# A change to a kernel

A Trainium2 kernel in raw Bass. Each change is traced through the code before it is run; then its result is given, and at the end why.

## The inputs

From the reference program:

~~~python
D_MODEL = 1024
BATCH = 1
SEQ = 256
DEPTH = 1
DEC_BATCH = 1
DEC_SEQ = 1024
PAST_LEN = 128
N_ATT_HEADS = 16
N_KV_GROUPS = 4
ATT_HEAD_DIM = D_MODEL // N_ATT_HEADS
ATT_WIDTH = N_ATT_HEADS * ATT_HEAD_DIM
KV_WIDTH = N_KV_GROUPS * ATT_HEAD_DIM
WINDOW = 128
BLOCK = 128
N_MLSTM_HEADS = 4
MLSTM_WIDTH = D_MODEL
MLSTM_HEAD_DIM = MLSTM_WIDTH // N_MLSTM_HEADS
CHUNK = 128
FORGET_BIAS = 3.0
D_FF = 2816
CONV_WIDTH = 3
EPS = 1e-6
SPLIT_SIZES = (ATT_WIDTH, KV_WIDTH, KV_WIDTH,
               MLSTM_WIDTH, MLSTM_WIDTH, MLSTM_WIDTH, MLSTM_WIDTH,
               2 * N_MLSTM_HEADS, 2 * N_MLSTM_HEADS, 2 * D_MODEL)
IN_WIDTH = int(sum(SPLIT_SIZES))
SPLIT_POINTS = tuple(int(c) for c in np.cumsum(SPLIT_SIZES)[:-1])
kernel_name = "hybrid_bidir_mlstm_swa_encoder"
F32 = jnp.float32
_drawn_inputs = setup_inputs
def setup_inputs(seed: int = 0) -> dict:
    key = jax.random.key(seed)
    ks = jax.random.split(key, 20)
    nrm = lambda k, shape, s: jax.random.normal(k, shape, F32) * s
    gain = lambda k, n: 1.0 + nrm(k, (DEPTH, n), 0.05)
    return {
        "x_prompt": nrm(ks[0], (BATCH, SEQ, D_MODEL), 1.0),
        "x_sample": nrm(ks[1], (DEC_BATCH, DEC_SEQ, D_MODEL), 1.0),
        "pre_mix_norm": gain(ks[2], D_MODEL),
        "w_in": nrm(ks[3], (DEPTH, D_MODEL, IN_WIDTH), D_MODEL ** -0.5),
        "b_in": nrm(ks[4], (DEPTH, IN_WIDTH), 0.02),
        "attn_sink": nrm(ks[5], (DEPTH, N_ATT_HEADS), 0.5),
        "mlstm_norm": gain(ks[6], MLSTM_WIDTH),
        "w_att_branch": nrm(ks[7], (DEPTH, ATT_WIDTH, D_MODEL), ATT_WIDTH ** -0.5),
        "w_mlstm_branch": nrm(ks[8], (DEPTH, MLSTM_WIDTH, D_MODEL), MLSTM_WIDTH ** -0.5),
        "w_out": nrm(ks[9], (DEPTH, D_MODEL, D_MODEL), D_MODEL ** -0.5),
        "post_mix_norm": gain(ks[10], D_MODEL),
        "pre_ffn_norm": gain(ks[11], D_MODEL),
        "w_ffn_up": nrm(ks[12], (DEPTH, D_MODEL, 2 * D_FF), D_MODEL ** -0.5),
        "ffn_conv_w": nrm(ks[13], (DEPTH, CONV_WIDTH, D_FF), CONV_WIDTH ** -0.5),
        "ffn_conv_b": nrm(ks[14], (DEPTH, D_FF), 0.02),
        "w_ffn_down": nrm(ks[15], (DEPTH, D_FF, D_MODEL), D_FF ** -0.5),
        "post_ffn_norm": gain(ks[16], D_MODEL),
    }
def setup_inputs(seed=0):
    import zlib
    import numpy as np
    out = dict(_drawn_inputs(seed))
    spreads = {}
    factors = {'attn_sink': 7.523, 'ffn_conv_b': 4.97}
    for name, (base, spread) in spreads.items():
        noise = np.random.default_rng([zlib.crc32(name.encode()), seed]).standard_normal(out[name].shape)
        drawn = base * np.exp(spread * noise) if base else spread * noise
        out[name] = __import__('jax').numpy.asarray(drawn.astype(out[name].dtype))
    for name, factor in factors.items():
        out[name] = (out[name] * factor).astype(out[name].dtype)
    return out
~~~

## The kernel

This version passes the check below. Parts that the changes do not touch are left out, as marked.

~~~python
import numpy as np
import concourse.bass as bass
from concourse import mybir
F32 = mybir.dt.float32
F32R = mybir.dt.float32r
ALU = mybir.AluOpType
ACT = mybir.ActivationFunctionType
AX = mybir.AxisListType
P = 128
D = 1024
KT = D // P
SEQ_A, SEQ_B = 256, 1024
T = SEQ_A + SEQ_B
NB = T // P
NB_A = SEQ_A // P
HEADS = 4
DH = 256
HD = 64
QPG = 4
FF = 2816
FT = FF // P
# ... lines 22 to 33 left out
U_B = 1 + HEADS * (M_UNITS + A_UNITS)
# ... lines 35 to 40 left out
FA = 16
# ... lines 42 to 44 left out
B_DOWNB = B_UPB + 2 * (FT - FA)
B_END = B_DOWNB + KT
S_AT = [3 * P * r for r in range(4)]
COLS_AT = 9
# ... lines 49 to 55 stand in the diff
def a_steps(h):
    return LAST_STEPS if h == HEADS - 1 else A_STEPS
def a_after(h):
# ... lines 59 to 69 left out
TURN_BANK = [6, 7, 5]
# ... lines 71 to 129 left out
    last = [("if", 0, 2)]
# ... lines 131 to 142 left out
    last = {}
# ... lines 144 to 148 left out
        last[bank] = (eng, count[eng])
    return out, count
GROUPS, GROUP_COUNT = group_tables()
def branch_last(p):
    return max(i for i, (u, _) in enumerate(BRANCH) if u == p % KT) + NBR * (p // KT)
def lin(f, h):
    if isinstance(h, int):
        return f(h)
    a, b = f(0), f(1)
    assert f(2) == 2 * b - a
    return h * (b - a) + a if b != a else a
def build(nc, w, xt, cols, bvo, sink, outs):
# ... lines 161 to 170 left out
    rows_d = nc.dram_tensor("rows_scratch", (4, 8, T), F32).ap()
# ... lines 172 to 174 left out
    def at(name, off, shape, dt=F32):
        return nc.alloc_sbuf_tensor_at(name, shape, dt, offset=base + off)
    unit_h = at("unit_h", 0, [P, SLOTS, KT, P], F32R)
    unit_l = at("unit_l", 20480, [P, SLOTS, KT, P], F32R)
    unit_raw = at("unit_raw", 20480, [P, SLOTS, KT, P])
    ht_h = at("ht_h", 40960, [P, KT, T], F32R)
# ... lines 181 to 212 stand in the diff
    o_ld = [at("o_ld_even", 205536, [P, 2, DH]), at("o_ld_odd", 207584, [P, 2, DH])]
    y_st = at("y_st", 209632, [P, 2, 2, P])
    small = at("small", 211680, [P, 64])
# ... lines 216 to 220 left out
    xs = at("xs", 143360, [P, KT, T])
    sq_x = at("sq_x", 81920, [P, KT, T])
# ... lines 223 to 260 left out
    ps = nc.alloc_psum_tensor("ps", [P, 8, 512], F32)
    def sem(name):
        return nc.alloc_semaphore(name)
# ... lines 264 to 281 left out
    ev_dve = sem("dense_evac_dve")
# ... lines 283 to 300 left out
    m_um = sem("m_rows_masked")
    m_x = sem("m_exp")
    m_sc = sem("m_scores_and_keys_turned")
# ... lines 304 to 310 stand in the diff
    m_c = [sem("m_state_fwd"), sem("m_state_bwd")]
    m_ol = [sem("m_o_loaded_even"), sem("m_o_loaded_odd")]
# ... lines 313 to 323 left out
    a_ql = sem("a_query_lo")
# ... lines 325 to 402 left out
    def bank_free(eng, key_of, h):
# ... lines 404 to 407 left out
        eng.wait_ge(s, lin(lambda k: GROUPS[key_of(k)][4][1], h))
# ... lines 409 to 417 left out
    def chunk_of(d, i):
        return i if d == 0 else NB - 1 - i
    def fresh(d, i):
        c = chunk_of(d, i)
        lo, hi = seq_of(c)
        return c == (lo if d == 0 else hi - 1)
    def updates(d, i):
        return i + 1 < NB and not fresh(d, i + 1)
    def updates_to(d, i):
# ... lines 427 to 432 stand in the diff
        return (6, 12)[i % 2]
    def tcol(q, d, h, c):
        return tokcol[:, q, bass.ds(h * NB + (d * HEADS * NB + c), 1)]
    ctx_block = nc.Block()
    with ctx_block as block:
        @block.sync
        def _(sp):
# ... lines 440 to 442 left out
            def load(unit_of, h):
                n1 = unit_of(1 if not isinstance(h, int) else h)
                slot = n1 % SLOTS
                if n1 >= SLOTS:
                    sp.wait_ge(d_done, lin(lambda k: GROUPS[LAST_GROUP[unit_of(k) - SLOTS]][0] + 1, h))
                sp.dma_start(unit_raw[:, slot], w[bass.ds(lin(unit_of, h), 1)]
                             .rearrange("o p (k c) -> (o p) k c", c=P)).then_inc(s_unit[slot], 16)
            def store_gate(k, h):
                for c, (a, b) in enumerate(CHUNKS):
                    pos = k * 3 + c
                    sp.wait_ge(ev_act, lin(lambda hh: GROUPS[("A", hh, pos)][3], h))
# ... lines 454 to 460 left out
            def m_loads(h, gates_h):
                for k in range(M_UNITS):
                    load(lambda hh, k=k: m_unit(hh + 1, k), h)
                    if k == 0:
                        store_gate(3, h)
# ... lines 466 to 471 stand in the diff
                for k in range(A_UNITS):
                    load(lambda hh, k=k: a_unit(hh, k), h)
# ... lines 474 to 488 left out
            sp.dma_start(bias_vo[:], bvo[0:1, :].to_broadcast([P, 2 * DH])).then_inc(s_bvo, 16)
            m_first[4]()
            m_first[5]()
            sp.wait_ge(ev_dve, GROUPS[("if", 0, 2)][3])
# ... lines 493 to 662 left out
        def _(pool):
# ... lines 664 to 675 left out
            def take(unit_of, h):
# ... lines 677 to 682 left out
                for k in range(0, KT, 2):
                    last = nc.gpsimd.tensor_tensor(unit_l[:, slot, k:k + 2], unit_raw[:, slot, k:k + 2],
# ... lines 685 to 692 left out
            def take_rest(n):
                slot = n % SLOTS
                pool.drain()
                for k in range(0, KT, 2):
                    last = nc.gpsimd.tensor_tensor(unit_l[:, slot, k:k + 2], unit_raw[:, slot, k:k + 2],
                                                   unit_h[:, slot, k:k + 2].bitcast(F32), ALU.subtract)
                last.then_inc(s_split, 1)
            def take_low(n):
                pool.wait_ge(s_wh, n)
                step = 2 if n < SLOTS else KT
                for k in range(0, KT, step):
                    last = nc.gpsimd.tensor_tensor(unit_l[:, n % SLOTS, k:k + step], unit_raw[:, n % SLOTS, k:k + step],
# ... lines 705 to 712 left out
            nc.gpsimd.tensor_tensor(unit_h[:, 0, :, low], unit_raw[:, 0, :, low], unit_h[:, 0, :, low].bitcast(F32),
                                    ALU.subtract).then_inc(s_split, 1)
            for n in range(1, 1 + M_UNITS):
                take_low(n)
            def mask_rows(i, h):
                pool.wait_ge(m_bw[i % 2], lin(lambda k: 16 * (5 * k + i // 2 + 1), h))
                nc.gpsimd.tensor_tensor(bw[:, i % 2, :, 0], bw[:, i % 2, :, 0], mask[:], ALU.add).then_inc(m_um, 1)
            def scale_queries(i, h):
                if i > 1:
                    pool.wait_ge(m_nd, lin(lambda k: NB * k + i, h))
                for d in range(2):
                    if not fresh(d, i):
                        c = chunk_of(d, i)
                        last = nc.gpsimd.tensor_tensor(qw[:, d], mq_t[:, :, c * P:(c + 1) * P],
# ... lines 727 to 761 stand in the diff
                        take(lambda k, u=A_TAKE.index(i) + 2: a_unit(k, u), h)
                if h == HEADS - 1:
                    take(lambda k: a_unit(k, A_UNITS - 1), h)
# ... lines 765 to 788 left out
            for p in range(B_UP0, B_END):
                pool.wait_ge(s_wh, high_of(p))
                slot = (U_B + p) % SLOTS
                for k in range(0, KT, 2):
                    last = nc.gpsimd.tensor_tensor(unit_l[:, slot, k:k + 2], unit_raw[:, slot, k:k + 2],
# ... lines 794 to 826 left out
        def halves_act(act):
# ... lines 828 to 906 left out
            for k in range(KT):
                act.wait_ge(s_used, used(B_DOWN0 + 3 * k + 2))
                unit_hi_b(act, B_DOWN0 + 3 * k + 4)
                dst = (cv, fs)[k % 2][:, 0:W0]
# ... lines 911 to 930 left out
            for k in range(KT):
                act.wait_ge(s_used, used(B_DOWNA + 2 * k + 1))
                dst = (cv, fs)[k % 2]
# ... lines 934 to 966 left out
        def _(act):
# ... lines 968 to 1003 left out
            def evac_m(g, h, shift=0):
                a, b = CHUNKS[g % 3]
                u = g // 3
                dst = (mq_t if u < 2 else mk_t)[:, u % 2, a:b]
# ... lines 1008 to 1066 left out
            def load_rows(i, h, shift=0):
                a, b = [(4 * d + h + shift) * NB + chunk_of(d, i) for d in range(2)]
                act.dma_start(bw[:, i % 2].rearrange("p d q t -> p d (q t)"),
                              uw_d.rearrange("(o n) q t -> o n (q t)", o=1)[:, a:b + 1:b - a]
                              .to_broadcast([P, 2, 2 * P])).then_inc(m_bw[i % 2], 16)
# ... lines 1072 to 1079 left out
            def evac_a(g, h):
                a, b = CHUNKS[g % 3]
                u = kinds(h)[g // 3]
                if u < 4:
                    if g >= 2:
                        act.wait_ge(s_gs[g % 2], lin(lambda k: 16 * (6 * k + g // 2), h))
                    evac(lambda k: ("A", k, g), h, g_st[:, g % 2, 0:b - a],
                         hc[:, HC_G + u:HC_G + u + 1]).then_inc(ev_act, 1)
                elif u < 6:
                    evac(lambda k: ("A", k, g), h, aq_t[:, u - 4, a:b], hc[:, HC_AQ + u - 4:HC_AQ + u - 3]
                         ).then_inc(ev_act, 1)
                else:
                    if g % 3 == 0:
                        act.wait_ge(m_nd, lin(lambda k: NB * (k + 1), h))
                    for r in range(2):
                        evac(lambda k: ("A", k, g), h, kk_t[r * HD:(r + 1) * HD, a:b],
                             hc[0:HD, HC_AKV:HC_AKV + 1], rows=slice(0, HD))
                    evac(lambda k: ("A", k, g), h, av_t[HD:P, a:b], hc[HD:P, HC_AKV:HC_AKV + 1],
                         rows=slice(HD, P)).then_inc(ev_act, 1)
# ... lines 1099 to 1105 left out
                     ).then_inc(ev_act, 1)
            def exponents(i, h):
                act.wait_ge(m_um, lin(lambda k: NB * k + i + 1, h))
# ... lines 1109 to 1117 stand in the diff
                nc.scalar.activation(mk_t.rearrange("p e (c t) -> p c e t", t=P)[:, i:NB - i:NB - 1 - 2 * i],
                                     ps[:, 7, :].rearrange("p (c e t) -> p c e t", c=2, e=2),
                                     ACT.Copy).then_inc(m_ev, 1)
# ... lines 1121 to 1146 stand in the diff
                        load_o(i + 2, h)
                for g in a_after(h):
                    evac_a(g, h)
                if dense:
# ... lines 1151 to 1157 left out
            def load_o(i, h):
                if i > 6:
                    act.wait_ge(m_ss, lin(lambda k: 5 * k + i - 6, h))
                for s in range(2):
                    act.wait_ge(s_os[s], lin(lambda k: 16 * 5 * (k + 1), h))
                for d in range(2):
                    act.dma_start(o_ld[i % 2][:, d, :], zo[bass.ds(h, 1), chunk_of(d, i)]
                                  .rearrange("o p t -> (o p) t")).then_inc(m_ol[i % 2], 16)
            def rstd(i, h):
                act.wait_ge(m_ss, lin(lambda k: 5 * k + i - 4, h))
                nc.scalar.activation(small[:, 8:10], small[:, gsum(i):gsum(i) + 2], ACT.Ln, bias=eps_col, scale=0.25 / DH)
                act.drain()
                nc.scalar.activation(small[:, 10:12], small[:, 8:10], ACT.Exp, scale=-0.5)
                act.drain()
                for d in range(2):
                    c = chunk_of(d, i)
                    last = nc.scalar.activation(h_acc[:, c], h_acc[:, c], ACT.Copy, scale=small[:, 10 + d:11 + d])
                last.then_inc(m_yn, 1)
            def finish_y(i, h):
                act.wait_ge(m_y, lin(lambda k: 5 * k + i - 4, h))
                if i > 5:
                    act.wait_ge(s_ym, lin(lambda k: 32 * (5 * k + i - 5), h))
                for dt in range(2):
                    last = nc.scalar.activation(y_st[:, dt], ps[:, 7, 256 * dt:256 * dt + 256]
                                                .rearrange("p (c t) -> p c t", c=2), ACT.Copy,
                                                scale=hc[:, HC_MLN + dt:HC_MLN + dt + 1])
                last.then_inc(m_ye, 1)
                act.wait_ge(m_ye, lin(lambda k: 5 * k + i - 4, h))
                for d in range(2):
                    c = chunk_of(d, i)
                    act.dma_start(ym_d.rearrange("(h e p) t -> h p e t", e=2, p=P)
                                  [bass.ds(h, 1), :, :, c * P:(c + 1) * P].rearrange("o p e t -> (o p) e t"),
                                  y_st[:, :, d, :]).then_inc(s_ym, 16)
# ... lines 1191 to 1312 left out
        def _(dve):
# ... lines 1314 to 1332 left out
            def if_sum(c):
                a, b = CHUNKS[c]
                rows = slice(0, 4 * HEADS)
                dve.wait_ge(s_ifl, c + 1)
                V.scalar_tensor_tensor(r_if[rows, a:b], ps[rows, GROUPS[("if", 0, c)][1], 0:b - a],
                                       colt[rows, C_IF:C_IF + 1], r_if[rows, a:b], ALU.add, ALU.add).then_inc(ev_dve, 1)
            def evac_vo(blk, h, shift=0):
                dve.wait_ge(d_done, lin(lambda k: GROUPS[("M", k + shift, 12 + blk)][0] + 1, h))
                if blk == 0:
                    dve.wait_ge(s_bvo, lin(lambda k: 16 * (k + shift + 1), h))
                if blk >= 2:
                    dve.wait_ge(s_os[blk % 2], lin(lambda k: 16 * (5 * (k + shift) + blk // 2), h))
                elif shift:
                    dve.wait_ge(s_os[blk % 2], lin(lambda k: 16 * 5 * (k + shift), h))
                bank = GROUPS[("M", h + shift, 12 + blk)][1]
                V.tensor_tensor(v_tok[:, blk, 0:DH], ps[:, bank, 0:DH], bias_vo[:, 0:DH], ALU.add)
                V.tensor_tensor(o_st[:, blk % 2], ps[:, bank, DH:2 * DH], bias_vo[:, DH:2 * DH],
                                ALU.add).then_inc(ev_dve, 1)
            for c, (a, b) in enumerate(CHUNKS):
# ... lines 1352 to 1354 left out
                if c == 1:
                    dve.wait_ge(s_cstp, 1)
                    V.scalar_tensor_tensor(absrel[:], absrel[:], -1.0, absrel[:], ALU.mult, ALU.max)
# ... lines 1358 to 1360 left out
                    V.tensor_tensor(absrel[:], absrel[:], y_st.rearrange("p a b t -> p (a b t)")[:, 0:3 * P], ALU.max)
                dve.wait_ge(s_rs, c + 1)
                for k in range(KT + 1):
                    if k < KT:
                        V.scalar_tensor_tensor(xs[:, k, a:b], xs[:, k, a:b], colt[:, C_PRE + k:C_PRE + k + 1],
                                               ps[:, 2 + c, 0:b - a], ALU.mult, ALU.mult).then_inc(s_xn, 1)
                    if k:
                        dve.wait_ge(s_xh, c * KT + k)
# ... lines 1369 to 1375 stand in the diff
            V.memset(r_mp[0:36], 0.0)
            dve.drain()
# ... lines 1378 to 1385 left out
            V.scalar_tensor_tensor(r_b[0:36], r_f[0:36], -1.0, r_f[0:36], ALU.mult, ALU.max).then_inc(p_abs, 1)
# ... lines 1387 to 1415 left out
            V.tensor_tensor(r_b[0:36].rearrange("p (c t) -> p c t", t=P),
                            r_li[0:36].rearrange("p (c t) -> p c t", t=P),
                            ulast[0:36].unsqueeze(2).to_broadcast([36, NB, P]), ALU.add)
            V.tensor_scalar(r_m[0:36], r_m[0:36], -1.0, None, ALU.mult).then_inc(p_args, 1)
            for blk in range(3, NB):
                if blk == COLS_AT:
                    dve.wait_ge(p_col, 1)
                    V.tensor_copy(tokcol[:], ps[:, 2, 0:320].rearrange("p (q r) -> p q r", q=4)).then_inc(p_tc, 1)
                evac_vo(blk, 0)
            def weights(i, h):
                if i < NB // 2:
# ... lines 1427 to 1433 stand in the diff
                dve.wait_ge(m_cu[d], lin(lambda k: 8 * k + updates_to(d, i), h))
                if i == 0 and h:
                    dve.wait_ge(s_ya, 16 * NB * h)
                src = ps[:, 5:7, 0:DH + 1]
                if fresh(d, i):
                    last = V.tensor_copy(c_st[:, d], src)
                else:
                    last = V.scalar_tensor_tensor(
                        c_st[:, d], c_st[:, d], decay[:, bass.ds(h * NB + (d * HEADS * NB + chunk_of(d, i)), 1)], src,
                        ALU.mult, ALU.add)
                last.then_inc(m_c[d], 1)
            def normalise_h(i, h):
# ... lines 1446 to 1453 left out
                for d in range(2):
# ... lines 1455 to 1457 left out
                    else:
                        last = V.scalar_tensor_tensor(h_acc[:, ch[d]], ps[:, 3 + d, 0:DH], small[:, 2 + d:3 + d],
                                                      h_acc[:, ch[d]], ALU.mult, ALU.add)
                last.then_inc(m_h, 1)
            def gated(i, h):
# ... lines 1463 to 1469 left out
                for d in range(2):
                    last = V.scalar_tensor_tensor(o[:, d], h_acc[:, ch[d]], 1.0, h_acc[:, ch[d]],
                                                  ALU.mult, ALU.mult, accum_out=small[:, gsum(i) + d:gsum(i) + d + 1])
                last.then_inc(m_ss, 1)
            def mlstm(h, dense):
                dve.drain()
                V.tensor_copy(hc[:, 0:2 * NB:2], tokcol[:, 2, bass.ds(h * NB, NB)])
                V.tensor_copy(hc[:, 1:2 * NB:2][:, ::-1], tokcol[:, 2, bass.ds(h * NB + HEADS * NB, NB)])
                V.tensor_copy(hc[:, HC_AQ:HC_AQ + 2], colt[:, bass.ds(h * 2 + C_AQ, 2)])
                V.tensor_copy(hc[:, HC_AKV:HC_AKV + 1], colt[:, bass.ds(h + C_AKV, 1)])
                V.tensor_copy(hc[:, HC_G:HC_G + 4], colt[:, bass.ds(h * 4 + C_G, 4)])
# ... lines 1481 to 1492 stand in the diff
            def scores_max(j, h):
                kb = kblocks(j)
# ... lines 1495 to 1499 left out
                for r in range(QPG):
                    V.scalar_tensor_tensor(prob[:, r, a:b], absrel[:, a:b], slope8[:, bass.ds(h * QPG + r, 1)],
# ... lines 1502 to 1822 left out
        def _(pe):
            mm = nc.tensor.matmul
            def in_unit(n):
                return (lambda k: unit_h[:, n % SLOTS, k]), (lambda k: unit_l[:, n % SLOTS, k])
            def dense(out_ap, unit, rhs, kts=KT, k_first=0, first=True, last=True, before=None):
                hi, lo = rhs
                for k in range(kts):
# ... lines 1830 to 1834 left out
                    ins = mm(out_ap, wl, hi(k + k_first), start=False, stop=last and k == kts - 1)
# ... lines 1836 to 1854 left out
            def vo_group(blk, h, shift=0):
# ... lines 1856 to 1859 left out
                if blk == 0 and h + shift == 0:
# ... lines 1861 to 1865 left out
                    for k in range(KT):
                        ins = mm(ps[:, bank, :], ht_h[:, k, t], unit_l[:, 0:4, k], start=False, stop=k == KT - 1)
# ... lines 1868 to 1871 left out
                for k in range(KT):
                    mm(ps[:, bank, :], ht_h[:, k, t], unit_h[:, 0:4, k], start=k == 0, stop=False)
                    mm(ps[:, bank, :], ht_h[:, k, t], unit_l[:, 0:4, k], start=False, stop=False)
                    ins = mm(ps[:, bank, :], ht_l[:, k, t], unit_h[:, 0:4, k], start=False, stop=k == KT - 1)
# ... lines 1876 to 1881 left out
            def if_group(c):
# ... lines 1883 to 1892 left out
                for k in range(KT):
                    ht_tile(k)
                    mm(out, unit_h[:, 0, k], ht_h[:, k, a:b], start=k == 0, stop=False)
                    ins = mm(out, unit_h[:, 0, k], ht_l[:, k, a:b], start=False, stop=k == KT - 1)
                    if k == KT - 1:
                        ins.then_inc(d_done, 1)
                    for g in BESIDE_IF[c]:
# ... lines 1900 to 1903 left out
                        ins = mm(beside, wl(k), ht_h[:, k, a:b], start=False, stop=k == KT - 1)
                        if k == KT - 1:
                            ins.then_inc(d_done, 1)
# ... lines 1907 to 1916 left out
            for g in range(12, 22):
                if g == 12 + COLS_AT:
                    pe.wait_ge(p_exp, 1)
                    pe.wait_ge(s_cstp, 1)
                    for q in range(4):
                        ins = nc.tensor.transpose(ps[:, 2, 80 * q:80 * q + 80], r80[0:80, q], ident[0:80, 0:80])
                    ins.then_inc(p_col, 1)
                m_dense(g, 0)
            pe.wait_ge(p_tc, 1)
            def m_scores(i, h):
                if i == 0:
                    pe.wait_ge(ev_act, lin(lambda k: GROUPS[("M", k, 11)][3], h))
                else:
                    pe.wait_ge(m_ev, lin(lambda k: NB // 2 * k + i, h))
                for n, c in enumerate((i, NB - 1 - i)):
                    t = slice(c * P, (c + 1) * P)
                    for dt in range(2):
                        nc.tensor.transpose(ps[:, 7, 256 * n + P * dt:256 * n + P * dt + P], mk_t[:, dt, t], ident[:])
                    for dt in range(2):
                        ins = mm(ps[:, 2, P * n:P * n + P], mk_t[:, dt, t], mq_t[:, dt, t], start=dt == 0, stop=dt == 1)
                ins.then_inc(m_sc, 1)
            def m_numden(i, h):
                if i == 0:
                    pe.wait_ge(ev_dve, lin(lambda k: GROUPS[("M", k, 21)][3], h))
# ... lines 1941 to 1949 stand in the diff
                    if not fresh(d, i):
                        pe.wait_ge(m_c[d], lin(lambda k: 8 * k + updates_to(d, i - 1), h))
                        for dt in range(2):
                            ins = mm(ps[:, 3 + d, 0:DH + 1], qw[:, d, dt], c_st[:, d, dt], start=False, stop=dt == 1)
                ins.then_inc(m_nd, 1)
# ... lines 1955 to 1961 stand in the diff
                if before:
# ... lines 1963 to 1971 stand in the diff
                if i > 5:
                    pe.wait_ge(m_ye, lin(lambda k: 5 * k + i - 5, h))
                for d in range(2):
                    for dt in range(2):
                        ins = nc.tensor.transpose(ps[:, 7, 256 * dt + P * d:256 * dt + P * d + P],
                                                  h_acc[:, chunk_of(d, i), dt * P:(dt + 1) * P], ident[:])
                ins.then_inc(m_y, 1)
            def turn_values(h):
                for c in range(NB):
                    bank, at_c = (5, c) if c < 6 else (6, c - 6)
                    ins = nc.tensor.transpose(ps[:, bank, at_c * HD:(at_c + 1) * HD],
                                              av_t[HD:P, c * P:(c + 1) * P], ident[HD:P, HD:P])
                ins.then_inc(a_avt, 1)
            def mlstm(h, is_dense):
                m_scores(0, h)
                for g in range(2):
                    unit_group("A", 0, g, h)
                for i in range(NB):
                    m_numden(i, h)
                    m_update(0, i, h)
# ... lines 1992 to 2003 stand in the diff
                    unit_group("A", g // 3, g % 3, h)
                def before_values(k):
                    if k == KT - 1:
                        for d in range(2):
                            pe.wait_ge(m_c[d], lin(lambda k: 8 * (k + 1), h))
                        pe.wait_ge(ev_act, GROUPS[("A", h, a_after(h)[-1])][3])
                if is_dense:
                    unit_group("M", 0, 0, h, 1, before=before_values)
# ... lines 2012 to 2017 left out
            def a_scores(j, h):
# ... lines 2019 to 2024 left out
                pe.wait_ge(a_ql, lin(lambda k: NB * k + j + 1, h))
                for r in range(QPG):
                    lo = S_AT[r] + a
                    while lo < S_AT[r] + b:
                        hi = min(S_AT[r] + b, (lo // 512 + 1) * 512)
                        k0 = (j - 1) * P + lo - S_AT[r]
                        for n, keys in enumerate((kk_h, kk_l)):
                            ins = mm(ps[:, 2 + lo // 512, lo % 512:lo % 512 + hi - lo], q_st[j > 0][:, r % 2, r // 2],
                                     keys[:, k0:k0 + hi - lo], start=n == 0, stop=n == 1)
                        lo = hi
                ins.then_inc(a_s_done, 1)
            def a_turn(j, h):
# ... lines 2037 to 2040 left out
                for n, blk in enumerate(kb):
# ... lines 2042 to 2046 left out
                    for r in range(QPG):
                        ins = nc.tensor.transpose(ps[:, TURN_BANK[n], r * P:(r + 1) * P], prob[:, r, o:o + P], ident[:])
# ... lines 2049 to 2051 left out
            def a_values(j, h):
# ... lines 2053 to 2056 left out
                for n, blk in enumerate(kb):
                    vals = v_block(blk).rearrange("p s e -> p (s e)")
                    mm(ps[:, 5, :], vals, prob_h[:, n], start=n == 0, stop=False)
                    ins = mm(ps[:, 5, :], vals, prob_l[:, n], start=False, stop=n == len(kb) - 1)
# ... lines 2061 to 2125 left out
            def chunks_of(bank0, p, hi, lo, chunks, **kw):
                for c, (a, b) in enumerate(chunks):
                    ins = dense(ps[:, bank0 + c, 0:b - a], in_unit(U_B + p), (lambda k: hi(k)[:, a:b], lambda k: lo(k)[:, a:b]),
                                **kw)
                return ins
            def feature_sum(st, m, bank):
                pe.wait_ge(q_acc[st], all_added(st, m))
                for c, (a, b) in enumerate(WCH[1] if st and m < 2 else WCH[0]):
                    ins = mm(ps[:, bank + c, 0:b - a], ones[:], acc[st][:, a:b], start=True, stop=True)
# ... lines 2135 to 2242 left out
            for c, (a, b) in enumerate(LAST_CH):
                for k in range(4, KT):
# ... lines 2245 to 2252 left out
                    ins = dense(ps[:, bank, 0:b - a], in_unit(U_B + B_DOWNB + k), f_rows(a, b), kts=FT - FA, k_first=FA)
# ... lines 2254 to 2343 left out
~~~

## The check

Each version is built for the chip and then run in the instruction-level simulator with its race detector on. The run must end, and the outputs must be finite and agree with the reference within bounds. A version can fail by a data race, a semaphore race, a deadlock, NaN or inf, wrong values, a read of memory that it has not written, or a refusal by the build. The simulator fills memory that was never written with NaN and refuses most reads of bytes that still belong to an earlier tile.

## Change 1, to the kernel above

~~~diff
--- before.py
+++ after.py
@@ -49,7 +49,7 @@
 FIRST_STORES = 6
 A_TAKE = [0, 1, 3, 4, 6]
 LAST_TAKE = [1, 3, 5, 7, NB]
-A_STEPS = [[2], [3, 4], [5, 6], [7], [8, 9], [10, 11], [12, 13], [14, 15], [16, 17], [18]]
+A_STEPS = [[2], [3, 4], [5, 6], [7], [8, 9], [10, 11], [12, 13], [14], [15, 16], [17, 18]]
 LAST_STEPS = [[g] for g in range(2, 12)]
 def kinds(h):
     return [2, 3, 4, 5, 6, 0, 1] if h == HEADS - 1 else list(range(7))
@@ -181,32 +181,38 @@
     ht_l = at("ht_l", 81920, [P, KT, T], F32R)
     mq_t = at("mq_t", 122880, [P, 2, T])
     mk_t = at("mk_t", 133120, [P, 2, T])
-    v_tok = at("v_tok", 143360, [P, NB, DH + 1])
-    h_acc = at("h_acc", 153664, [P, NB, DH])
-    c_st = at("c_st", 163904, [P, 2, 2, DH + 1])
-    prob = at("prob", 153664, [P, QPG, 3 * P])
-    prob_h = at("prob_h", 159808, [P, 3, QPG * P], F32R)
+    v_tok = at("v_tok", 143360, [P, NB, DH + 2])
+    v_hi = at("v_hi", 143360, [P, NB, DH + 2], F32R)
+    v_lo = at("v_lo", 168064, [P, NB, DH], F32R)
+    h_acc = at("h_acc", 153696, [P, NB, DH])
+    c_st = at("c_st", 163936, [P, 2, 2, DH + 1])
+    prob = at("prob", 153696, [P, QPG, 3 * P])
+    prob_h = at("prob_h", 159840, [P, 3, QPG * P], F32R)
     prob_l = at("prob_l", 199392, [P, 3, QPG * P], F32R)
-    ya_st = at("ya_st", 165952, [HD, QPG, P])
-    aq_t = at("aq_t", 168032, [P, 2, T])
-    kk_t = at("kk_t", 178272, [P, T])
-    av_t = at("av_t", 183392, [P, T])
-    s_sv = at("s_sv", 178272, [P, NB // 2, 2, P])
-    bw = at("bw", 183392, [P, 2, 2, 2, P])
-    ident = at("ident", 188512, [P, P])
-    mask = at("mask", 189024, [P, 2, P])
-    absrel = at("absrel", 190048, [P, 3 * P])
-    tokcol = at("tokcol", 191584, [P, 4, 2 * HEADS * NB])
-    decay = at("decay", 193376, [P, 2 * HEADS * NB])
+    ya_st = at("ya_st", 165984, [HD, QPG, P])
+    aq_t = at("aq_t", 168064, [P, 2, T])
+    kk_t = at("kk_t", 178304, [P, T])
+    av_t = at("av_t", 183424, [P, T])
+    s_sv = at("s_sv", 178304, [P, NB // 2, 2, P])
+    bw = at("bw", 183424, [P, 2, 2, 2, P])
+    ex_l = at("ex_l", 183424, [P, 2, 2, 2, P], F32R)
+    ident = at("ident", 188544, [P, P])
+    mask = at("mask", 189056, [P, 2, P])
+    absrel = at("absrel", 190080, [P, 3 * P])
+    tokcol = at("tokcol", 191616, [P, 4, 2 * HEADS * NB])
+    decay = at("decay", 193408, [P, 2 * HEADS * NB])
     slope8 = at("slope8", 193792, [P, 16])
     sinks = at("sinks", 193856, [P, 16])
     bias_vo = at("bias_vo", 194240, [P, 2 * DH])
-    ex = [at("ex_0", 196288, [P, 2, P]), at("ex_1", 187488, [P, 2, P])]
+    ex = [at("ex_0", 196288, [P, 2, P]), at("ex_1", 187520, [P, 2, P])]
     qw = at("qw", 197312, [P, 2, 2, P])
     wk = at("wk", 199392, [P, 2, DH])
+    ex_h = [at("ex_h0", 196288, [P, 2, P], F32R), at("ex_h1", 187520, [P, 2, P], F32R)]
+    wk_l = at("wk_l", 199392, [P, 2, DH], F32R)
+    wk_h = at("wk_h", 194240, [P, 2, DH], F32R)
     v_hl = [at("v_hl_a", 196288, [P, 6, 2, HD], F32R), at("v_hl_b", 207584, [P, NB - 6, 2, HD], F32R)]
-    kk_h = at("kk_h", 183392, [P, T], F32R)
-    kk_l = at("kk_l", 178272, [P, T], F32R)
+    kk_h = at("kk_h", 183424, [P, T], F32R)
+    kk_l = at("kk_l", 178304, [P, T], F32R)
     q_st = [at("q_st_first", 205536, [P, 2, 2, P], F32R), at("q_st", 209632, [P, 2, 2, P], F32R)]
     g_st = at("g_st", 201440, [P, 2, 512])
     o_st = at("o_st", 205536, [P, 2, DH])
@@ -304,7 +310,14 @@
     m_ev = sem("m_scores_and_keys_kept")
     m_a = sem("m_weights")
     m_q = sem("m_query_scaled")
-    m_wk = sem("m_wk")
+    m_va = sem("m_values_rounded")
+    m_vl = sem("m_values_lo")
+    m_v = sem("m_values_hi")
+    m_am = sem("m_weights_whole")
+    m_eh = sem("m_weights_hi")
+    m_ks = [sem("m_keys_scaled_fwd"), sem("m_keys_scaled_bwd")]
+    m_kh = [sem("m_keys_scaled_hi_fwd"), sem("m_keys_scaled_hi_bwd")]
+    m_wk = [sem("m_wk_fwd"), sem("m_wk_bwd")]
     m_nd = sem("m_numden")
     m_h = sem("m_numden_read")
     m_cu = [sem("m_update_fwd"), sem("m_update_bwd")]
@@ -427,6 +440,12 @@
         return sum(updates(d, n) for n in range(i + 1))
     def side(d, i):
         return int(chunk_of(d, i) >= NB // 2)
+    def pair(i):
+        return slice(i, NB - i, NB - 1 - 2 * i)
+    def low_place(c):
+        return 9 - 2 * c if c < NB // 2 else 8 - 2 * (NB - 1 - c)
+    def low_pair(i):
+        return v_lo[:, 8 - 2 * i:10 - 2 * i][:, ::-1]
     def o_loads(i, h):
         return (3 * h + (i - 5) // 2 + 1) if i % 2 else (2 * h + (i - 6) // 2 + 1)
     def gsum(i):
@@ -466,6 +485,8 @@
                     if k == 3:
                         if gates_h is not None:
                             sp.wait_ge(ev_dve, GROUPS[("M", gates_h, 21)][3])
+                        for d in range(2):
+                            sp.wait_ge(m_cu[d], 8 * (h + 1))
                         sp.dma_start(bias_vo[:], bvo[bass.ds(h + 1, 1), :].to_broadcast([P, 2 * DH])
                                      ).then_inc(s_bvo, 16)
             def a_loads(h):
@@ -727,35 +748,50 @@
                                                        bw[:, i % 2, d, 1].unsqueeze(1).to_broadcast([P, 2, P]),
                                                        ALU.mult)
                 last.then_inc(m_q, 1)
-            def scale_keys(i, h):
+            def scale_keys(d, i, h, done):
+                if not updates(d, i):
+                    return
                 if i < NB // 2:
-                    pool.wait_ge(m_ev, lin(lambda k: NB // 2 * k + i + 1, h))
-                for d in range(2):
-                    if i and updates_to(d, i - 1):
-                        pool.wait_ge(m_cu[d], lin(lambda k: 8 * k + updates_to(d, i - 1), h))
-                for d in range(2):
-                    if updates(d, i):
-                        c = chunk_of(d, i)
-                        last = nc.gpsimd.tensor_tensor(wk[:, d].rearrange("p (e t) -> p e t", e=2),
-                                                       mk_t[:, :, c * P:(c + 1) * P],
-                                                       tcol(3, d, h, c).unsqueeze(2).to_broadcast([P, 2, P]),
-                                                       ALU.mult)
-                last.then_inc(m_wk, 1)
+                    pool.wait_ge(m_ev, NB // 2 * h + i + 1)
+                if i and updates_to(d, i - 1):
+                    pool.wait_ge(m_cu[d], 8 * h + updates_to(d, i - 1))
+                c = chunk_of(d, i)
+                nc.gpsimd.tensor_tensor(wk[:, d].rearrange("p (e t) -> p e t", e=2), mk_t[:, :, c * P:(c + 1) * P],
+                                        tcol(3, d, h, c).unsqueeze(2).to_broadcast([P, 2, P]), ALU.mult
+                                        ).then_inc(done[d], 1)
+            def keys_low(d, i, h):
+                if not updates(d, i):
+                    return
+                pool.wait_ge(m_kh[d], 8 * h + updates_to(d, i))
+                nc.gpsimd.tensor_tensor(wk_l[:, d], wk[:, d], wk_h[:, d].bitcast(F32), ALU.subtract
+                                        ).then_inc(m_wk[d], 1)
             def mlstm(h):
                 take(lambda k: a_unit(k, 0), h)
                 for i in range(2):
                     mask_rows(i, h)
                 pool.wait_ge(m_sel, lin(lambda k: k + 1, h))
-                scale_keys(0, h)
+                whole = h == HEADS - 1
+                for d in range(2):
+                    scale_keys(d, 0, h, m_wk if whole else m_ks)
+                for d in range(2):
+                    if not whole:
+                        keys_low(d, 0, h)
                 take(lambda k: a_unit(k, 1), h)
                 for i in range(NB - 1):
                     scale_queries(i + 1, h)
                     if h == HEADS - 1 and i in LAST_TAKE:
                         take_high(a_unit(h, LAST_TAKE.index(i) + 2))
-                    if i + 1 < NB - 1:
-                        scale_keys(i + 1, h)
+                    if whole:
+                        for d in range(2):
+                            scale_keys(d, i + 1, h, m_wk)
+                    else:
+                        scale_keys(0, i + 1, h, m_ks)
                     if i + 2 < NB:
                         mask_rows(i + 2, h)
+                    if not whole:
+                        keys_low(0, i + 1, h)
+                        scale_keys(1, i + 1, h, m_ks)
+                        keys_low(1, i + 1, h)
                     if h == HEADS - 1 and i in LAST_TAKE:
                         take_rest(a_unit(h, LAST_TAKE.index(i) + 2))
                     if h < HEADS - 1 and i in A_TAKE:
@@ -1109,9 +1145,25 @@
                 if i >= 2:
                     act.wait_ge(m_nd, lin(lambda k: NB * k + i - 1, h))
                 for d in range(2):
-                    last = nc.scalar.activation(ex[i % 2][:, side(d, i)], bw[:, i % 2, d, 0], ACT.Exp,
-                                                bias=tcol(0, d, h, chunk_of(d, i)))
+                    dst = ex[i % 2][:, side(d, i)] if h == HEADS - 1 else bw[:, i % 2, d, 0]
+                    last = nc.scalar.activation(dst, bw[:, i % 2, d, 0], ACT.Exp, bias=tcol(0, d, h, chunk_of(d, i)))
                 last.then_inc(m_x, 1)
+            def weights_high(i, h):
+                act.wait_ge(m_am, NB * h + i + 1)
+                nc.scalar.activation(ex_h[i % 2][:], bw[:, i % 2, :, 0], ACT.Identity).then_inc(m_eh, 1)
+            def keys_high(d, i, h):
+                if updates(d, i):
+                    act.wait_ge(m_ks[d], 8 * h + updates_to(d, i))
+                    nc.scalar.activation(wk_h[:, d], wk[:, d], ACT.Identity).then_inc(m_kh[d], 1)
+            def round_values(i, h):
+                if i == 0:
+                    act.wait_ge(ev_dve, GROUPS[("M", h, 21)][3])
+                    if h:
+                        act.wait_ge(a_ql, NB * h)
+                nc.scalar.activation(low_pair(i), v_tok[:, pair(i), 0:DH], ACT.Identity).then_inc(m_va, 1)
+            def values_high(i, h):
+                act.wait_ge(m_vl, NB // 2 * h + i + 1)
+                nc.scalar.activation(v_hi[:, pair(i), 0:DH], v_tok[:, pair(i), 0:DH], ACT.Identity).then_inc(m_v, 1)
             def keep_scores(i, h):
                 act.wait_ge(m_sc, lin(lambda k: NB // 2 * k + i + 1, h))
                 nc.scalar.activation(s_sv[:, i], ps[:, 2, 0:2 * P].rearrange("p (c t) -> p c t", c=2), ACT.Copy)
@@ -1121,26 +1173,56 @@
             def mlstm(h, dense):
                 act.wait_ge(m_sel, lin(lambda k: k + 1, h))
                 exponents(0, h)
+                if dense:
+                    round_values(0, h)
                 keep_scores(0, h)
+                if dense:
+                    for d in range(2):
+                        keys_high(d, 0, h)
+                    weights_high(0, h)
                 evac_a(0, h)
+                if dense:
+                    values_high(0, h)
                 exponents(1, h)
                 evac_a(1, h)
-                for i in range(NB):
+                for i in range(NB if dense else 0):
+                    if 1 <= i < NB - 1:
+                        exponents(i + 1, h)
+                    if i + 1 < NB // 2:
+                        round_values(i + 1, h)
+                    if i == 3:
+                        nc.scalar.preload_act_table_set("natural_log_exp_and_others")
+                    if i > 5:
+                        finish_y(i - 1, h)
+                    if i + 1 < NB // 2:
+                        keep_scores(i + 1, h)
+                    keys_high(0, i + 1, h)
+                    if i + 1 < NB:
+                        weights_high(i + 1, h)
+                    evac_a(a_steps(h)[i][0], h)
+                    if i + 2 < NB:
+                        load_rows(i + 2, h)
+                    if i + 1 < NB // 2:
+                        values_high(i + 1, h)
+                    keys_high(1, i + 1, h)
+                    for g in a_steps(h)[i][1:]:
+                        evac_a(g, h)
+                    if i >= 5:
+                        rstd(i, h)
+                    if 3 <= i < NB - 2:
+                        load_o(i + 2, h)
+                for i in range(0 if dense else NB):
                     if 1 <= i < NB - 1:
                         exponents(i + 1, h)
                     if i == 3:
                         nc.scalar.preload_act_table_set("natural_log_exp_and_others")
                     if i > 5:
                         finish_y(i - 1, h)
-                    if i + 1 < NB // 2 and len(a_steps(h)[i]) < 2:
+                    if i + 1 < NB // 2:
                         keep_scores(i + 1, h)
                     evac_a(a_steps(h)[i][0], h)
                     if i + 2 < NB:
                         load_rows(i + 2, h)
-                    if i + 1 < NB // 2 and len(a_steps(h)[i]) == 2:
-                        keep_scores(i + 1, h)
-                    for g in a_steps(h)[i][1:]:
-                        evac_a(g, h)
                     if i >= 5:
                         rstd(i, h)
                     if 3 <= i < NB - 2:
@@ -1369,7 +1451,7 @@
                         V.tensor_tensor(ht_l[:, k - 1, a:b], xs[:, k - 1, a:b], ht_h[:, k - 1, a:b].bitcast(F32),
                                         ALU.subtract).then_inc(s_htd, 1)
             dve.drain()
-            V.memset(v_tok[:, :, DH:DH + 1], 1.0)
+            V.memset(v_tok[:, :, DH:DH + 2], 1.0)
             V.memset(r_li[0:36], 0.0)
             V.memset(r_f[0:36], 0.0)
             V.memset(r_m[0:36], 0.0)
@@ -1427,7 +1509,20 @@
                     dve.wait_ge(m_ev, lin(lambda k: NB // 2 * k + i + 1, h))
                 dve.wait_ge(m_x, lin(lambda k: NB * k + i + 1, h))
                 kept = s_sv[:, min(i, NB - 1 - i)]
-                V.tensor_tensor(ex[i % 2][:], ex[i % 2][:], kept, ALU.mult).then_inc(m_a, 1)
+                if h == HEADS - 1:
+                    V.tensor_tensor(ex[i % 2][:], ex[i % 2][:], kept, ALU.mult).then_inc(m_a, 1)
+                    return
+                if i >= NB // 2:
+                    kept = kept[:, ::-1]
+                V.tensor_tensor(bw[:, i % 2, :, 0], bw[:, i % 2, :, 0], kept, ALU.mult).then_inc(m_am, 1)
+            def weights_low(i, h):
+                dve.wait_ge(m_eh, NB * h + i + 1)
+                V.tensor_tensor(ex_l[:, i % 2, :, 0], bw[:, i % 2, :, 0], ex_h[i % 2][:].bitcast(F32), ALU.subtract
+                                ).then_inc(m_a, 1)
+            def values_low(i, h):
+                dve.wait_ge(m_va, NB // 2 * h + i + 1)
+                V.tensor_tensor(low_pair(i), v_tok[:, pair(i), 0:DH], low_pair(i).bitcast(F32), ALU.subtract
+                                ).then_inc(m_vl, 1)
             def state(d, i, h):
                 if not updates(d, i):
                     return
@@ -1481,12 +1576,20 @@
                 V.tensor_copy(hc[:, HC_MLN:HC_MLN + 2], colt[:, bass.ds(h * 2 + C_MLN, 2)]).then_inc(m_sel, 1)
                 if dense:
                     next_columns(h + 1)
+                if dense:
+                    values_low(0, h)
                 weights(0, h)
+                if dense:
+                    weights_low(0, h)
                 for i in range(NB):
                     normalise_h(i, h)
                     state(0, i, h)
                     if i + 1 < NB:
                         weights(i + 1, h)
+                    if dense and i + 1 < NB // 2:
+                        values_low(i + 1, h)
+                    if dense and i + 1 < NB:
+                        weights_low(i + 1, h)
                     if i >= 5:
                         gated(i, h)
                     state(1, i, h)
@@ -1941,9 +2044,18 @@
                 else:
                     pe.wait_ge(m_h, lin(lambda k: NB * k + i, h))
                 pe.wait_ge(m_a, lin(lambda k: NB * k + i + 1, h))
-                for d in range(2):
-                    ins = mm(ps[:, 3 + d, 0:DH + 1], ex[i % 2][:, side(d, i)], v_tok[:, chunk_of(d, i)],
-                             start=True, stop=fresh(d, i))
+                if h == HEADS - 1:
+                    for d in range(2):
+                        ins = mm(ps[:, 3 + d, 0:DH + 1], ex[i % 2][:, side(d, i)], v_tok[:, chunk_of(d, i), 0:DH + 1],
+                                 start=True, stop=fresh(d, i))
+                else:
+                    pe.wait_ge(m_v, NB // 2 * h + min(i, NB // 2 - 1) + 1)
+                    for d in range(2):
+                        c = chunk_of(d, i)
+                        mm(ps[:, 3 + d, 0:DH + 2], ex_h[i % 2][:, d], v_hi[:, c], start=True, stop=False)
+                        mm(ps[:, 3 + d, 0:DH + 2], ex_l[:, i % 2, d, 0], v_hi[:, c], start=False, stop=False)
+                        ins = mm(ps[:, 3 + d, 0:DH], ex_h[i % 2][:, d], v_lo[:, low_place(c)], start=False,
+                                 stop=fresh(d, i))
                 if i:
                     pe.wait_ge(m_q, lin(lambda k: 9 * k + i, h))
                 for d in range(2):
@@ -1955,7 +2067,7 @@
             def m_update(d, i, h):
                 if not updates(d, i):
                     return
-                pe.wait_ge(m_wk, lin(lambda k: 9 * k + i + 1, h))
+                pe.wait_ge(m_wk[d], 8 * h + updates_to(d, i))
                 if i == 0 and d == 0 and h:
                     pe.wait_ge(a_o, NB * h)
                 before = updates_to(1 - d, i - 1 if d == 0 else i)
@@ -1963,9 +2075,15 @@
                     pe.wait_ge(m_c[1 - d], lin(lambda k: 8 * k + before, h))
                 if updates_to(d, i) > 1:
                     pe.wait_ge(m_c[d], lin(lambda k: 8 * k + updates_to(d, i) - 1, h))
+                c = chunk_of(d, i)
                 for dt in range(2):
-                    ins = mm(ps[:, 5 + dt, 0:DH + 1], wk[:, d, dt * P:(dt + 1) * P], v_tok[:, chunk_of(d, i)],
-                             start=True, stop=True)
+                    half = slice(dt * P, (dt + 1) * P)
+                    if h == HEADS - 1:
+                        ins = mm(ps[:, 5 + dt, 0:DH + 1], wk[:, d, half], v_tok[:, c, 0:DH + 1], start=True, stop=True)
+                        continue
+                    mm(ps[:, 5 + dt, 0:DH + 2], wk_h[:, d, half], v_hi[:, c], start=True, stop=False)
+                    mm(ps[:, 5 + dt, 0:DH + 2], wk_l[:, d, half], v_hi[:, c], start=False, stop=False)
+                    ins = mm(ps[:, 5 + dt, 0:DH], wk_h[:, d, half], v_lo[:, low_place(c)], start=False, stop=True)
                 ins.then_inc(m_cu[d], 1)
             def m_turn(i, h):
                 pe.wait_ge(m_yn, lin(lambda k: 5 * k + i - 4, h))
@@ -1992,12 +2110,10 @@
                     if i > 5:
                         m_turn(i - 1, h)
                     steps = a_steps(h)[i]
-                    if i + 1 < NB // 2 and len(steps) < 2:
+                    if i + 1 < NB // 2:
                         m_scores(i + 1, h)
                     unit_group("A", steps[0] // 3, steps[0] % 3, h)
                     m_update(1, i, h)
-                    if i + 1 < NB // 2 and len(steps) == 2:
-                        m_scores(i + 1, h)
                     for g in steps[1:]:
                         unit_group("A", g // 3, g % 3, h)
                 for g in a_after(h):
~~~

### Trace

1. Hunks in order.
   - `A_STEPS`: group 15 moves to step 8, group 17 to step 9.
   - Layout: `v_tok` row is 258; `v_hi`, `v_lo`, `ex_l`, `ex_h`, `wk_l`, `wk_h` are new aliases; tensors from `h_acc` to `tokcol` except `prob_l`, and `decay`, `ex_1`, `kk_h` and `kk_l`, shift by 32 bytes.
   - Semaphores: `m_wk` becomes two; `m_va`, `m_vl`, `m_v`, `m_am`, `m_eh`, `m_ks`, `m_kh` are added.
   - Helpers `pair`, `low_place`, `low_pair`.
   - SP: the `bias_vo` load waits for `m_cu`.
   - Pool: keys are scaled per direction, with `keys_low`.
   - ACT: rounding steps and a new dense loop.
   - DVE: memset of two ones columns, `weights_low`, `values_low`.
   - PE: three-pass products in banks 3 to 6, `m_scores` before the first group.

2. Space. `v_tok` takes 10·258·4 = 10320, ending at 153680, below 153696. `h_acc` ends at 163936, `c_st` at 168048, `aq_t` and `v_lo` at 178304, `kk_t` at 183424, `av_t` at 188544. `bw` ends at 187520, where `ex_1` begins. `prob` ends at 159840, `prob_h` at 165984, `ya_st` at 168032. `tokcol` ends at 192896, `decay` at 193728. The printed pieces fit. Whether an unprinted tensor lies between `tokcol` and `decay` is not shown.

3. Indices. Values 0: `pair(0)` is chunks 0, 9; `low_pair(0)` is places 9, 8. `low_place(0)` = 9 and `low_place(9)` = 8, so they match. At 4: chunks 4, 5 go to places 1, 0, and `low_place` gives 1 and 0. The weights: for i ≥ 5 direction 0 has the high chunk, and `kept[:, ::-1]` puts it at d=0; PE reads `ex_h[i % 2][:, d]`. Agreement holds.

4. Does `v_lo` survive the evacuations into `aq_t`? Place p is 1024 bytes, two query tiles of 512 bytes. Steps 5 to 9 read places {0,1}, {2,3}, {4,5}, {6,7}, {8,9}, the even place for direction 0. `CHUNKS` is not printed. With bounds 256, 768, 1280: group 12 (step 6) covers place 0; 13 covers 1, 2; 14 (step 7, first) covers 3, 4. Place 4 is chunk 7, whose `m_numden(7)` and `m_update(0, 7)` precede group 14. Group 15 covers 5, 16 covers 6, 7 after `m_update(1, 8)`, and 17 covers 8, 9 in step 9 after `m_numden(9)`. `evac_a` waits on the group, and matmuls complete in order, so this closes. With bounds 512, 1024, 1280, group 16 would hit place 8 one step early. The printed lines do not decide it; nothing printed shows that second split.

5. Is `v_lo` free at its first write? `round_values(0, h)` waits `ev_dve` for group 21 and `a_ql` ≥ 10h, the low queries of the previous head. The sum of rounds is 5 per head, and all waits use `NB // 2 * h + i + 1`. `values_low` waits `m_va`, `values_high` waits `m_vl` before overwriting `v_tok` in place, PE waits `m_v` at min(i, 4)+1. Every chunk is covered.

6. In-place weights. ACT `exponents` writes `bw`, DVE multiplies (`m_am`), ACT writes `ex_h` (`m_eh`), DVE writes `ex_l` over `bw` (`m_a`). The same-engine read of `bw` by `weights_low` is fenced through `m_am` and `m_eh`. May `load_rows(i + 2)` overwrite `ex_l` before PE read it? It follows `evac_a(a_steps(h)[i][0], h)`, whose group PE issues after `m_numden(i)`. `ex_h` slot reuse at i+1 follows the `m_nd` ≥ 10h+i wait in `exponents(i + 1)`. Both are ordered. `av_t` over `bw` and `ex_1` waits `m_nd` ≥ 10(h+1).

7. Keys. Direction 0 skips updates at 1 and 9, direction 1 at 7 and 9: 8 each. `m_ks`, `m_kh`, `m_wk` gain 8 per dense head; in head 3 `scale_keys(d, ..., m_wk)` continues from 24. `scale_keys` waits `m_cu[d]`, so PE has finished with `wk_l` and `wk_h`. At i=0 its `m_ev` wait follows PE's scores, behind the old `prob_l` reads.

8. `wk_h` lies on `bias_vo`. ACT writes it after group 21's evacuation. The next bias DMA waits `m_cu` ≥ 8(h+1), which follows Pool's reads too. Can that SP wait deadlock? A unit is 4096 bytes and the unit buffer 20480, so five slots. The k=3 load already needs unit A5's last group, 17, in step 9, after every update was issued. No new cycle arises.

9. Deadlock, head start. ACT: `exponents(0)`, rounding, `keep_scores(0)` gives `m_ev`; Pool scales both keys; ACT `keys_high`; Pool lows. DVE `values_low(0)`, `weights(0)`, ACT `weights_high(0)`, DVE `weights_low(0)`. PE groups 0 and 1 precede `m_numden(0)`. Everything advances.

10. Step 0: PE `m_scores(1)` precedes group 2, matching `keep_scores(1)` before `evac_a(2)`. Pool's `mask_rows(2)` needs `load_rows(2)`, which ACT issues before `keys_high(1, 1)`; Pool reaches `scale_keys(1, 1)` after. Middle trip i=6: `finish_y(5)` needs `m_turn(5)`, after `m_update(0, 6)`, whose key high came from ACT trip 5. `weights_high(7)` needs `state(0, 6)`, which that update feeds. `keys_high(1, 7)` returns at once, since direction 1 has no update there. Group 12 then needs unit 4, taken at i=3. Last trip: `keys_high(d, 10)` returns; group 18 needs unit 6, taken at i=6. No cycle.

11. Direct `GROUPS[("M", h, 21)]` needs integer h; `evac_vo` and `before_values` index `GROUPS` with h directly, which fits unrolled heads.

12. PE legality. 258 columns is 1032 bytes in a 2 KiB bank. The first pass has `start=True` over 0:258 and the later ones accumulate over a subset, so bits are set where they add. The denominator column lacks only the value's low part, which is zero for ones. In `m_update` the `stop` pass of the three covers 0:256 only; the Trainium skill says `last_mm` has no observable effect. `v_hi` reads ones stored through the F32 name; 1.0 needs no rounding, though a builder rule is not shown.

13. The riskiest access is `aq_t` evacuation over `v_lo`; it closes by the order of `unit_group` after the updates under the split in step 4, and the new `A_STEPS` keeps group 17 to step 9. Semaphores, rounding and reuse close on every printed line. The forecast is a pass, with doubt left on the unseen `CHUNKS` and hidden tensor offsets.

Verdict before the run: it passes the check (chance of passing: 75 in 100).

### Result

The version read memory that it had not written, or went out of bounds.

~~~text
RuntimeError: Attempt to read data for sbuf tensor v_hi_57 (id: 14) accessed memory that's potentially conflicting with
  - v_tok_56 (line 176, 
~~~

## Trying a fix

The message, cut after "line 176,", refuses a read of `v_hi_57` on bytes belonging to `v_tok_56`; both are allocated through `at`. `values_high` writes `v_hi` only in columns 0:256. Columns 256 and 257 come from `V.memset(v_tok[:, :, DH:DH + 2], 1.0)`, yet the dense products read all 258 columns of `v_hi[:, c]`. The new `v_hi` operand set this off; step 12 noted the ones but saw only rounding. The ones must be stored under the reader's name in heads 0 to 2 and under `v_tok` in head 3. Writing them once as `v_hi` would break head 3; copying only in `values_high` would read `v_hi` bytes as `v_tok` in head 1. So `evac_vo` renews them every head and `values_high` converts the whole row.

~~~diff
--- before.py
+++ after.py
@@ -1164,5 +1164,5 @@
             def values_high(i, h):
                 act.wait_ge(m_vl, NB // 2 * h + i + 1)
-                nc.scalar.activation(v_hi[:, pair(i), 0:DH], v_tok[:, pair(i), 0:DH], ACT.Identity).then_inc(m_v, 1)
+                nc.scalar.activation(v_hi[:, pair(i)], v_tok[:, pair(i)], ACT.Identity).then_inc(m_v, 1)
             def keep_scores(i, h):
                 act.wait_ge(m_sc, lin(lambda k: NB // 2 * k + i + 1, h))
@@ -1428,4 +1428,5 @@
                     dve.wait_ge(s_os[blk % 2], lin(lambda k: 16 * 5 * (k + shift), h))
                 bank = GROUPS[("M", h + shift, 12 + blk)][1]
+                V.memset(v_tok[:, blk, DH:DH + 2], 1.0)
                 V.tensor_tensor(v_tok[:, blk, 0:DH], ps[:, bank, 0:DH], bias_vo[:, 0:DH], ALU.add)
                 V.tensor_tensor(o_st[:, blk % 2], ps[:, bank, DH:2 * DH], bias_vo[:, DH:2 * DH],
~~~

Each row is now wholly `v_tok` until `values_high`, then wholly `v_hi` until the next `evac_vo`; head 3 reads `v_tok` throughout. The new memset shares the waits and the `ev_dve` increment of its block, and `m_v` covers the two added columns, so no count changes and no space is added. The remaining doubt is a second fault hidden by this early stop: the unprinted `CHUNKS`, or a tensor in the gap behind `tokcol`. Chance of passing: 76 in 100.

The patched version passed the check.

The run confirms that the read is accepted and that no second fault shows in the check; no chip ran it. By value the patch only quiets the check: the same 1.0 is stored again at the same addresses. It gives up no part of the change and adds one small memset per block. The first memset of the ones, left in place, looks redundant beside it. Neither edit was tested alone. Of the calls of `evac_vo`, only those for blocks 3 to 9 of head 0 are printed, so the claim that it renews every row in every head rests on lines left out.

## Why change 1 failed

The deciding rule comes from the check: it refuses most reads under one name of bytes last written under another, even where both names lie at one offset with one shape.

The kernel before the change read `v_tok[:, chunk_of(d, i)]`, the name that the memset wrote.

On a chip the memset left 1.0 at those very addresses, ordered before PE by the later `ev_dve` and `m_v` waits, so only the checker objects; 1.0 needs no rounding numerically.

The trace in hindsight. Step 12 reached the bytes and dropped them: it asked whether the value was right and left an unseen builder rule open, and it saw that the ones were stored through the F32 name, but it did not hold that against the check's own text, which refuses most reads of bytes that belong to an earlier tile.

Step 5's "Every chunk is covered" is true, but of chunks alone; the step never compared the written width, 256, with the read width, 258. Step 13's "rounding and reuse close on every printed line" is false, because it carries that omission on, and the step ranks the `aq_t` over `v_lo` access as the riskiest instead. The patched version passed with that access unchanged. Under the split it assumed, step 4's place arithmetic recounts correctly, as does the layout arithmetic of step 2.

To carry over. When a change adds a second name over bytes that another name already holds, compare the full slice written under that name with the full slice read under it, constant columns included, and check again when the next loop trip returns to the old name.
